# A change to a kernel

A Trainium2 kernel in raw Bass. Each change is traced through the code before it is run; then its result is given, and at the end why.

## The inputs

From the reference program:

~~~python
D_MODEL = 1024
BATCH = 1
SEQ = 2048
DEPTH = 1
C_CONV = 512
CONV_WIDTH = 31
N_HEADS = 8
HEAD_DIM = 64
H_IDX = 8
D_IDX = 64
TOPK_MAX = 256
Q_BLOCK = 128
D_FF = 2816
N_BRANCH = 2
RMS_EPS = 1e-6
LN_EPS = 1e-5
IN_SIZES = (2 * C_CONV, N_HEADS * HEAD_DIM, HEAD_DIM, HEAD_DIM, H_IDX * D_IDX, D_IDX, H_IDX, N_BRANCH * D_MODEL)
N_IN = 2 * C_CONV + N_HEADS * HEAD_DIM + 2 * HEAD_DIM + H_IDX * D_IDX + D_IDX + H_IDX + N_BRANCH * D_MODEL
kernel_name = "hybrid_conformer_conv_dsa_gated_block"
_drawn_inputs = setup_inputs
def setup_inputs(seed: int = 0) -> dict:
    key = jax.random.key(seed)
    ks = jax.random.split(key, 20)
    f32 = jnp.float32
    def nrm(k, shape, fan_in):
        return jax.random.normal(k, shape, f32) * (fan_in ** -0.5)
    def gain(k, shape):
        return 1.0 + 0.02 * jax.random.normal(k, shape, f32)
    return {
        "x": jax.random.normal(ks[0], (BATCH, SEQ, D_MODEL), f32),
        "norm_mix": gain(ks[1], (DEPTH, D_MODEL)),
        "w_in": nrm(ks[2], (DEPTH, D_MODEL, N_IN), D_MODEL),
        "b_gate": 0.02 * jax.random.normal(ks[3], (DEPTH, N_BRANCH * D_MODEL), f32),
        "conv_w": nrm(ks[4], (DEPTH, CONV_WIDTH, C_CONV), CONV_WIDTH),
        "conv_b": 0.02 * jax.random.normal(ks[5], (DEPTH, C_CONV), f32),
        "conv_ln_g": gain(ks[6], (DEPTH, C_CONV)),
        "conv_ln_b": 0.02 * jax.random.normal(ks[7], (DEPTH, C_CONV), f32),
        "w_conv_out": nrm(ks[8], (DEPTH, C_CONV, D_MODEL), C_CONV),
        "w_attn_out": nrm(ks[9], (DEPTH, N_HEADS * HEAD_DIM, D_MODEL), N_HEADS * HEAD_DIM),
        "w_out": nrm(ks[10], (DEPTH, D_MODEL, D_MODEL), D_MODEL),
        "norm_ffn": gain(ks[11], (DEPTH, D_MODEL)),
        "w_ffn_gate": nrm(ks[12], (DEPTH, D_MODEL, D_FF), D_MODEL),
        "w_ffn_up": nrm(ks[13], (DEPTH, D_MODEL, D_FF), D_MODEL),
        "w_ffn_down": nrm(ks[14], (DEPTH, D_FF, D_MODEL), D_FF),
        "norm_final": gain(ks[15], (D_MODEL,)),
    }
def setup_inputs(seed=0):
    import zlib
    import numpy as np
    out = dict(_drawn_inputs(seed))
    spreads = {}
    factors = {'b_gate': 8.0,
     'conv_b': 4.221,
     'conv_ln_g': 6.853,
     'conv_ln_b': 8.0,
     'norm_ffn': 4.074,
     'norm_final': 2.862}
    for name, (base, spread) in spreads.items():
        noise = np.random.default_rng([zlib.crc32(name.encode()), seed]).standard_normal(out[name].shape)
        drawn = base * np.exp(spread * noise) if base else spread * noise
        out[name] = __import__('jax').numpy.asarray(drawn.astype(out[name].dtype))
    for name, factor in factors.items():
        out[name] = (out[name] * factor).astype(out[name].dtype)
    return out
~~~

## The kernel

This version passes the check below. Parts that the changes do not touch are left out, as marked.

~~~python
import concourse.bass as bass
from concourse import mybir
from concourse.bass import ds
from contextlib import ExitStack
def build_block(nc, A):
    f32, f32r = mybir.dt.float32, mybir.dt.float32r
    ALU, ACT, AX = mybir.AluOpType, mybir.ActivationFunctionType, mybir.AxisListType
    P = 128
    SEQ, D = A["x"].shape[1], A["x"].shape[2]
    CC = A["conv_b"].shape[1]
    TAPS = A["conv_w"].shape[1]
    DFF = A["w_ffn_gate"].shape[2]
    HEADS, DH, TOPK = 8, 64, 256
    RMS_EPS, LN_EPS = 1e-6, 1e-5
    ROWS = 512
    GROUPS = SEQ // ROWS
    RT = ROWS // P
    KD = D // P
    KC = CC // P
    NF = DFF // P
    PARTS = [8, 8, 6]
    assert sum(PARTS) == NF
    ROUNDS = TOPK // 8
    MARK = -3.0e38
    MASKED = -3.0e37
    BIG = 1.0e30
    COL_A, COL_GT = 0, CC
    COL_Q = 2 * CC
    COL_KV = COL_Q + HEADS * DH
    COL_QI = COL_KV + 2 * DH
    COL_KIWI = COL_QI + HEADS * DH
    COL_GA = COL_KIWI + DH + HEADS
    COL_GB = COL_GA + D
    N_CONV, N_Q, N_GATE, N_CO = 2 * KC, 2 * HEADS * DH // P, KD, KC
    A_CONV, A_Q = 0, N_CONV
    A_KV = A_Q + N_Q
    A_KIWI = A_KV + 1
    A_GB = A_KIWI + 1
    A_GA = A_GB + N_GATE
    A_CO = A_GA + N_GATE
    LEN = {"A": A_CO + N_CO, "C": HEADS * DH // P + KD, "F": 3 * NF}
    ORDER = [("A", 0), ("C", 0)]
# ... lines 43 to 45 left out
    BASE, TOTAL = {}, 0
    for ph in ORDER:
        BASE[ph] = TOTAL
        TOTAL += LEN[ph[0]]
        assert LEN[ph[0]] % 2 == 0
    def blocks(g):
        return range(RT * g, RT * g + RT)
    def picks(b):
        return (b + 1) * P > TOPK
    def units(b):
        n = (b + 1) * P
        return [(s, min(512, n - s)) for s in range(0, n, 512)]
    IDX_UNITS = [sum(HEADS * len(units(b)) for b in blocks(g) if picks(b)) for g in range(GROUPS)]
    PICKED = [sum(picks(b) for b in blocks(g)) for g in range(GROUPS)]
    x_v = A["x"][0].rearrange("(t p) d -> p t d", p=P)
    out_v = A["out"][0].rearrange("(t p) d -> p t d", p=P)
    win_v = A["w_in"][0].rearrange("(k p) n -> p k n", p=P)
    wco_v = A["w_conv_out"][0].rearrange("(k p) n -> p k n", p=P)
    wao_v = A["w_attn_out"][0].rearrange("(k p) n -> p k n", p=P)
# ... lines 65 to 68 left out
    gb_dram = nc.dram_tensor("gate_b_scratch", (GROUPS, P, KD, ROWS), f32, kind="Internal").ap()
    ma_dram = nc.dram_tensor("conv_branch_scratch", (GROUPS, P, KD, ROWS), f32, kind="Internal").ap()
    x1_dram = nc.dram_tensor("x1_scratch", (GROUPS, P, RT, D), f32, kind="Internal").ap()
    qs_dram = nc.dram_tensor("q_scratch", (GROUPS, P, HEADS, ROWS), f32, kind="Internal").ap()
    ctx = ExitStack()
    with ctx:
        def sb(name, shape, dt):
            return ctx.enter_context(nc.sbuf_tensor(name, shape, dt))
        def region(first, second):
            with nc.sbuf_tensor(*first) as a:
                pass
            return a, sb(*second)
        def sem(name):
            return ctx.enter_context(nc.semaphore(name))
        attn, HT = region(("attn", [P, 2 * KD * ROWS], f32), ("HT", [P, 2, KD, ROWS], f32r))
        att = attn[:, 0:4 * ROWS].rearrange("p (j n) -> p j n", j=4)
        rsb = attn[:, 4 * ROWS:4 * ROWS + 2 * P].rearrange("p (s n) -> p s n", s=2)
        bcs = attn[:, 4 * ROWS + 2 * P:4 * ROWS + 4 * P].rearrange("p (s n) -> p s n", s=2)
        probs, HF = region(("probs", [P, 2, 2, SEQ], f32), ("HF", [P, 2, KD, ROWS], f32r))
        XR, QS = region(("XR", [P, RT, D], f32), ("QS", [P, HEADS, ROWS], f32r))
        QI = sb("QI", [P, HEADS, ROWS], f32r)
        M = QI[:, :, :].rearrange("p (m a) n -> p m (a n)", m=2)
        ATS = QI[:, :, :].rearrange("p (m a) n -> p m a n", m=2)
        KH = sb("KH", [P, SEQ], f32r)
        KL = sb("KL", [P, SEQ], f32r)
        IH = sb("IH", [P, SEQ], f32r)
        IL = sb("IL", [P, SEQ], f32r)
        VV = sb("VV", [P, 2, SEQ // P, DH], f32r)
        WH = sb("WH", [P, 2, 1024], f32r)
        WL = sb("WL", [P, 2, 1024], f32r)
        RAW = sb("RAW", [P, 2, 1024], f32)
        TMP, PT = region(("TMP", [P, 4, 512], f32), ("PT", [P, 2, 2, 512], f32r))
        W = sb("W", [P, KC * (ROWS + TAPS - 1) + KC * ROWS + KD * ROWS], f32)
        XT = W[:, 0:RT * D].rearrange("p (t d) -> p t d", t=RT)
        XN = W[:, RT * D:(RT + 2) * D].rearrange("p (t d) -> p t d", t=2)
        W_USED = (RT + 2) * D
        GW = ROWS + TAPS - 1
        GLU = W[:, 0:KC * GW].rearrange("p (c n) -> p c n", c=KC)
        ACC = W[:, KC * GW:KC * GW + KC * ROWS].rearrange("p (c n) -> p c n", c=KC)
        SGA = W[:, KC * GW + KC * ROWS:].rearrange("p (c n) -> p c n", c=KD)
        SC = W[:, 0:RT * SEQ].rearrange("p (t n) -> p t n", t=RT)
        GB = W[:, 0:KD * ROWS].rearrange("p (c n) -> p c n", c=KD)
        MA = W[:, KD * ROWS:2 * KD * ROWS].rearrange("p (c n) -> p c n", c=KD)
        HIST = sb("HIST", [P, KC, TAPS - 1], f32)
# ... lines 113 to 123 left out
        ssq = sb("ssq", [P, 4, 8], f32)
# ... lines 125 to 128 left out
        PS = ctx.enter_context(nc.psum_tensor("PS", [P, 8, 512], f32))
        V_MIX, V_FFN, V_BG, V_CB, V_LG, V_LB = 0, 8, 16, 32, 36, 40
        w_in_slot = [sem("w_arrived0"), sem("w_arrived1")]
        w_hi, w_lo, w_used = sem("w_hi"), sem("w_lo"), sem("w_used")
# ... lines 133 to 144 left out
        qs_out, qs_in = sem("qs_out"), sem("qs_in")
# ... lines 146 to 151 left out
        gm_in, mg_sum, mg_hi, mg_ready = sem("gates_in"), sem("merged_sum"), sem("merged_hi"), sem("merged_ready")
        xr_in, wo_psum, x1_done, x1_out = sem("xr_in"), sem("wo_psum"), sem("x1_done"), sem("x1_out")
        x1_in, sg_done, up_done, h_prod, h_hi, h_ready = sem("x1_in"), sem("silu_done"), sem("up_copied"), sem("h_product"), sem("h_hi"), sem("h_ready")
        y_copied, y_added = sem("y_copied"), sem("y_added")
        gain_in, f_ssq, f_rstd, f_scaled, f_gained, y_out = sem("gain_in"), sem("f_ssq"), sem("f_rstd"), sem("f_scaled"), sem("f_gained"), sem("y_out")
        def s_bank(b, head):
            return 2 * (head % 2) if len(units(b)) <= 2 else 0
        def halves(b):
            mid = min(b + 1, 2 * ((b + 3) // 4))
            return [(0, mid), (mid, b + 1)]
        PT_END = []
# ... lines 163 to 165 left out
        def att_j(j):
            return att[:, j, 0:ROWS]
        block = ctx.enter_context(nc.Block())
        @block.sync
        def _(sp):
            def load(c, slot, dst, src):
                if not isinstance(c, int) or c >= 2:
                    sp.wait_ge(w_lo, c - 1)
                sp.dma_start(dst, src).then_inc(w_in_slot[slot], 16)
            def cols(slot, k):
                return RAW[:, slot, :].rearrange("p (k n) -> p k n", k=k)
            for ph, g in ORDER:
                c0 = BASE[ph, g]
                if ph == "A":
                    for c in range(KC):
                        load(c0 + 2 * c, 0, cols(0, KD), win_v[:, :, COL_GT + P * c:COL_GT + P * (c + 1)])
                        load(c0 + 2 * c + 1, 1, cols(1, KD), win_v[:, :, COL_A + P * c:COL_A + P * (c + 1)])
                    for col, at, n in ((COL_Q, A_Q, 4), (COL_QI, A_Q + 4, 4)):
                        with sp.Fori(0, n // 2) as i:
                            for u in range(2):
                                load(c0 + at + u + 2 * i, u, cols(u, KD), win_v[:, :, ds(col + P * u + 2 * P * i, P)])
                    load(c0 + A_KV, 0, cols(0, KD), win_v[:, :, COL_KV:COL_KV + P])
                    load(c0 + A_KIWI, 1, cols(1, KD), win_v[:, :, COL_KIWI:COL_KIWI + P])
                    for col, at in ((COL_GB, A_GB), (COL_GA, A_GA)):
                        with sp.Fori(0, KD // 2) as i:
                            for u in range(2):
                                load(c0 + at + u + 2 * i, u, cols(u, KD), win_v[:, :, ds(col + P * u + 2 * P * i, P)])
                    with sp.Fori(0, N_CO // 2) as i:
                        for u in range(2):
                            load(c0 + A_CO + u + 2 * i, u, cols(u, KC), wco_v[:, :, ds(2 * P * u + 4 * P * i, 2 * P)])
                elif ph == "C":
                    with sp.Fori(0, KC // 2) as i:
                        for u in range(2):
                            load(c0 + u + 2 * i, u, cols(u, KC), wao_v[:, :, ds(2 * P * u + 4 * P * i, 2 * P)])
                    with sp.Fori(0, KD // 2) as i:
                        for u in range(2):
                            load(c0 + KC + u + 2 * i, u, cols(u, 1), wout_v[:, ds(u + 2 * i, 1), :])
                else:
                    f0 = 0
                    for n in PARTS:
                        with sp.Fori(0, n) as i:
                            load(c0 + 2 * i, 0, cols(0, KD), wg_v[:, :, ds(f0 * P + P * i, P)])
                            load(c0 + 2 * i + 1, 1, cols(1, KD), wu_v[:, :, ds(f0 * P + P * i, P)])
                        c0 += 2 * n
                        for j in range(n):
                            load(c0 + j, (c0 + j) % 2, cols((c0 + j) % 2, 1), wd_v[:, f0 + j:f0 + j + 1, :])
                        c0 += n
                        f0 += n
            for s in range(2):
                sp.wait_ge(gb_out[s], 16 * GROUPS * KD // 2)
                sp.wait_ge(ma_out[s], 16 * GROUPS * KD // 2)
            sp.wait_ge(x1_out, 16 * GROUPS)
            sp.wait_ge(qs_out, 16 * (GROUPS - 1))
            sp.wait_ge(y_out, 16 * GROUPS)
        @block.gpsimd
        def _(pool):
            steps = [0]
            def chained(ins):
                steps[0] += 1
                ins.then_inc(gstep, 1)
                pool.wait_ge(gstep, steps[0])
            def lo(c, slot):
                pool.wait_ge(w_hi, c + 1)
                nc.gpsimd.tensor_tensor(out=WL[:, slot, :], in0=RAW[:, slot, :], in1=WH[:, slot, :].bitcast(f32),
                                        op=ALU.subtract).then_inc(w_lo, 1)
            def lo_run(c0, n):
                with pool.Fori(0, n // 2) as i:
                    for u in range(2):
                        lo(c0 + u + 2 * i, u)
# ... lines 235 to 244 left out
            def hidden(n, base_h, up_to):
                pass
            h_done = 0
            y_done = 0
            for ph, g in ORDER:
# ... lines 250 to 253 left out
                for n in PARTS:
                    base_h = h_done
                    def product(j):
                        s = j % 2
                        pool.wait_ge(sg_done, base_h + j + 1)
                        pool.wait_ge(up_done, base_h + j + 1)
                        nc.gpsimd.tensor_tensor(out=TMP[:, s, :], in0=TMP[:, s, :], in1=TMP[:, 2 + s, :],
                                                op=ALU.mult).then_inc(h_prod, 1)
                    def h_lo(j):
                        pool.wait_ge(h_hi, base_h + j + 1)
                        nc.gpsimd.tensor_tensor(out=HT[:, 1, j, :], in0=TMP[:, j % 2, :], in1=HT[:, 0, j, :].bitcast(f32),
                                                op=ALU.subtract).then_inc(h_ready, 1)
                    for j in range(n):
                        lo(c0 + 2 * j, 0)
                        lo(c0 + 2 * j + 1, 1)
                        if j >= 1:
                            product(j - 1)
                            h_lo(j - 1)
                    c0 += 2 * n
                    lo(c0, c0 % 2)
                    lo(c0 + 1, (c0 + 1) % 2)
                    product(n - 1)
                    h_lo(n - 1)
                    h_done += n
                    for j in range(2, n):
                        lo(c0 + j, (c0 + j) % 2)
                    c0 += n
                    if n == PARTS[0]:
                        pool.wait_ge(x1_in, 16 * (g + 1))
                    for i in range(2 * RT):
                        t, half = RT - 1 - i // 2, i % 2
                        pool.wait_ge(y_copied, y_done + 1)
                        if y_done >= 1:
                            pool.wait_ge(y_added, y_done)
                        xr = XR[:, t, 512 * half:512 * half + 512]
                        nc.gpsimd.tensor_tensor(out=xr, in0=xr, in1=TMP[:, y_done % 4, :], op=ALU.add).then_inc(y_added, 1)
                        y_done += 1
                pool.wait_ge(f_ssq, RT * (g + 1))
                ms, y, t, hf = (ssq[:, i, 4:8] for i in range(4))
                chained(nc.gpsimd.tensor_scalar(ms, ssq[:, 3, 0:4], 1.0 / D, RMS_EPS, ALU.mult, ALU.add))
                chained(nc.gpsimd.memset(hf, -0.5))
                chained(nc.gpsimd.tensor_tensor(out=y, in0=ms, in1=hf, op=ALU.pow))
                chained(nc.gpsimd.tensor_tensor(out=t, in0=y, in1=y, op=ALU.mult))
                chained(nc.gpsimd.tensor_tensor(out=t, in0=t, in1=ms, op=ALU.mult))
                chained(nc.gpsimd.tensor_scalar(t, t, -0.5, 1.5, ALU.mult, ALU.add))
                nc.gpsimd.tensor_tensor(out=y, in0=y, in1=t, op=ALU.mult).then_inc(f_rstd, 1)
                pool.wait_ge(gain_in, 16 * (g + 1))
                for t in range(RT):
                    pool.wait_ge(f_scaled, RT * g + t + 1)
                    nc.gpsimd.tensor_tensor(out=XR[:, t, :], in0=XR[:, t, :], in1=TMP[:, 0:2, :].rearrange("p a n -> p (a n)"),
                                            op=ALU.mult).then_inc(f_gained, 1)
        @block.scalar
        def _(act):
            def hi(c, slot):
                if isinstance(c, int) and c >= TOTAL:
                    return
                half = (c // 2 if isinstance(c, int) else None)
                act.wait_ge(w_in_slot[slot], hi_wait(c, slot))
                if not isinstance(c, int) or c >= 2:
                    act.wait_ge(w_used, c - 1)
                nc.scalar.activation(WH[:, slot, :], RAW[:, slot, :], ACT.Copy).then_inc(w_hi, 1)
            def hi_wait(c, slot):
                return (c - slot) * 8 + 16
            def used(c):
                act.wait_ge(w_used, c + 1)
            act.dma_start(vrow[V_MIX:V_MIX + 8, :], A["norm_mix"][0].rearrange("(k p) -> k p", p=P)).then_inc(consts_in, 16)
            act.dma_start(vrow[V_FFN:V_FFN + 8, :], A["norm_ffn"][0].rearrange("(k p) -> k p", p=P)).then_inc(consts_in, 16)
# ... lines 321 to 325 left out
            N_CONSTS = 7
            n_step = [0]
            def row_ssq(t, src, dst, done):
                nc.scalar.activation(PS[:, 2 * t:2 * t + 2, :].rearrange("p a n -> p (a n)"), src, ACT.Square, accum_out=dst).then_inc(done, 1)
            idx_done, head_done, pt_done, pair_done, h_done, y_done = 0, 0, 0, 0, 0, 0
            norms = 0
            def norm_rows(src, free_waits):
                nonlocal norms
                for t in range(RT):
                    row_ssq(t, src[:, t, :], ssq[:, 0, t:t + 1], ssq_done)
                act.wait_ge(sqrt_done, 2 * norms + 1)
                nc.scalar.activation(ssq[:, 2, 0:4], ssq[:, 1, 0:4], ACT.Sqrt).then_inc(sqrt_done, 1)
                act.wait_ge(rstd_done, norms + 1)
                for t in range(RT):
                    if norms * RT + t >= 2:
                        act.wait_ge(xn_used, norms * RT + t - 1)
                    nc.scalar.activation(XN[:, t % 2, :], src[:, t, :], ACT.Copy,
                                         scale=ssq[:, 2, t:t + 1]).then_inc(xn_ready, 1)
                norms += 1
            def transposed_hi(dst, vec, n):
# ... lines 346 to 351 left out
            for ph, g in ORDER:
                c0 = BASE[ph, g]
                if ph == "A":
# ... lines 355 to 447 left out
                    if g > 0:
                        act.wait_ge(q_free, 4 + (N_Q + 2) * (g + 1))
                        act.dma_start(qs_dram[g], QS[:, :, :].bitcast(f32)).then_inc(qs_out, 16)
                    for b in blocks(g):
                        if not picks(b):
                            continue
                        for h in range(HEADS):
                            for s, w in units(b):
# ... lines 456 to 458 left out
                                nc.scalar.activation(TMP[:, idx_done % 4, 0:w], PS[:, idx_done % 8, 0:w], ACT.Relu,
                                                     scale=DH ** -0.5).then_inc(idx_relu, 1)
                                idx_done += 1
                elif ph == "C":
                    if g > 0:
                        act.wait_ge(y_out, 16 * g)
                        act.wait_ge(qs_out, 16 * g)
                        act.dma_start(QS[:, :, :].bitcast(f32), qs_dram[g]).then_inc(qs_in, 16)
                    def evacuate(lo_t, hi_t):
                        nonlocal pt_done
                        for t2 in range(lo_t, hi_t, 2):
                            w = min(2, hi_t - t2) * 2 * P
                            s = pt_done % 2
                            act.wait_ge(pt_psum, pt_done + 1)
                            if pt_done >= 2:
                                act.wait_ge(pt_used, pt_done - 1)
                            nc.scalar.activation(PT[:, s, 0, 0:w], PS[:, 4 + s, 0:w], ACT.Copy).then_inc(pt_hi, 1)
                            pt_done += 1
                    def weigh(n):
# ... lines 478 to 533 left out
                else:
                    if g < GROUPS - 1:
                        act.wait_ge(qs_out, 16 * (g + 1))
                    act.wait_ge(x1_out, 16 * (g + 1))
                    if g == 0 or True:
                        act.dma_start(XR[:, :, :], x1_dram[g]).then_inc(x1_in, 16)
                    if g < GROUPS - 1:
                        act.wait_ge(idx_sum, sum(IDX_UNITS[:g + 2]))
                    for n in PARTS:
                        base_h = h_done
                        def h_hi_part(j):
                            act.wait_ge(h_prod, base_h + j + 1)
                            nc.scalar.activation(HT[:, 0, j, :], TMP[:, j % 2, :], ACT.Copy).then_inc(h_hi, 1)
                        if y_done:
                            act.wait_ge(y_added, y_done)
                        for j in range(n):
                            s = j % 2
                            used(c0 + 2 * j)
                            if j >= 2:
                                act.wait_ge(h_ready, base_h + j - 1)
                            nc.scalar.activation(TMP[:, s, :], PS[:, 0, :], ACT.Silu).then_inc(sg_done, 1)
                            hi(c0 + 2 * j + 2, 0)
                            used(c0 + 2 * j + 1)
                            nc.scalar.activation(TMP[:, 2 + s, :], PS[:, 1, :], ACT.Copy).then_inc(up_done, 1)
                            hi(c0 + 2 * j + 3, 1)
                            if j >= 1:
                                h_hi_part(j - 1)
                        c0 += 2 * n
                        h_hi_part(n - 1)
                        h_done += n
                        for j in range(n):
                            used(c0 + j)
                            hi(c0 + j + 2, (c0 + j) % 2)
                            if j == 0:
                                act.wait_ge(h_ready, h_done)
                        c0 += n
                        for i in range(2 * RT):
                            t, half = RT - 1 - i // 2, i % 2
                            if i >= 4:
                                act.wait_ge(y_added, y_done - 3)
                            nc.scalar.activation(TMP[:, y_done % 4, :], PS[:, 2 * t + half, :], ACT.Copy).then_inc(y_copied, 1)
                            y_done += 1
                    act.wait_ge(y_added, y_done)
                    act.dma_start(TMP[:, 0:2, :].rearrange("p a n -> p (a n)"),
                                  A["norm_final"].rearrange("(a n) -> a n", a=1).to_broadcast([P, D])).then_inc(gain_in, 16)
                    for t in range(RT):
                        row_ssq(t, XR[:, t, :], ssq[:, 3, t:t + 1], f_ssq)
                    act.wait_ge(f_rstd, g + 1)
                    for t in range(RT):
                        nc.scalar.activation(XR[:, t, :], XR[:, t, :], ACT.Copy, scale=ssq[:, 1, 4 + t:5 + t]).then_inc(f_scaled, 1)
                    act.wait_ge(f_gained, RT * (g + 1))
                    act.dma_start(out_v[:, RT * g:RT * g + RT, :], XR[:, :, :]).then_inc(y_out, 16)
        @block.vector
        def _(dve):
            steps = [0]
            def chained(ins):
                steps[0] += 1
                ins.then_inc(dstep, 1)
                dve.wait_ge(dstep, steps[0])
            norms = 0
            idx_done, picked, head_done, pt_done, pair_done, conv_n, masks = 0, 0, 0, 0, 0, 0, 0
            def rstd_rows():
                nonlocal norms
                dve.wait_ge(ssq_done, RT * (norms + 1))
                ms, y, t = ssq[:, 1, 0:4], ssq[:, 2, 0:4], ssq[:, 3, 4:8]
                if norms == 0 or True:
                    nc.vector.tensor_scalar(ms, ssq[:, 0, 0:4], 1.0 / D, RMS_EPS, ALU.mult, ALU.add).then_inc(sqrt_done, 1)
                dve.wait_ge(sqrt_done, 2 * norms + 2)
                newton(ms, y, t2rows, rstd_done)
                norms += 1
            t2rows = m8[:, 0:4]
            def newton(ms, y, t, done):
                chained(nc.vector.reciprocal(y, y))
                chained(nc.vector.tensor_tensor(out=t, in0=y, in1=y, op=ALU.mult))
                chained(nc.vector.tensor_tensor(out=t, in0=t, in1=ms, op=ALU.mult))
                chained(nc.vector.tensor_scalar(t, t, -0.5, 1.5, ALU.mult, ALU.add))
                nc.vector.tensor_tensor(out=y, in0=y, in1=t, op=ALU.mult).then_inc(done, 1)
            def transposed_lo(dst, vec, n):
                for k in range(KD):
                    dve.wait_ge(t_hi, n * KD + k + 1)
                    nc.vector.scalar_tensor_tensor(out=dst[:, 1, k, :], in0=PS[:, k, :], scalar=vcol[:, vec + k:vec + k + 1],
                                                   in1=dst[:, 0, k, :].bitcast(f32), op0=ALU.mult,
                                                   op1=ALU.subtract).then_inc(t_ready, 1)
# ... lines 617 to 638 left out
            for ph, g in ORDER:
# ... lines 640 to 747 left out
                elif ph == "C":
# ... lines 749 to 759 left out
                    def evacuate(lo_t, hi_t):
                        nonlocal pt_done
                        for t2 in range(lo_t, hi_t, 2):
                            w = min(2, hi_t - t2) * 2 * P
                            s = pt_done % 2
                            dve.wait_ge(pt_hi, pt_done + 1)
                            nc.vector.tensor_tensor(out=PT[:, s, 1, 0:w], in0=PS[:, 4 + s, 0:w], in1=PT[:, s, 0, 0:w].bitcast(f32),
                                                    op=ALU.subtract).then_inc(pt_ready, 1)
                            pt_done += 1
# ... lines 769 to 826 left out
                    dve.wait_ge(xr_in, 16 * (g + 1))
                    dve.wait_ge(w_used, c0 + LEN["C"])
                    for t in range(RT):
                        nc.vector.tensor_tensor(out=XR[:, t, :], in0=PS[:, 2 * t:2 * t + 2, :].rearrange("p a n -> p (a n)"),
                                                in1=XR[:, t, :], op=ALU.add).then_inc(x1_done, 1)
                    rstd_rows()
                    transposed_lo(HF, V_FFN, 2 * g + 1)
        @block.tensor
        def _(pe):
            mm = nc.tensor.matmul
            def rows_t(n):
                for t in range(RT):
# ... lines 839 to 841 left out
                    ins.then_inc(xn_used, 1)
            def col_chunk(c, slot, bank, src, ready=None, ready_at=0):
                pe.wait_ge(w_lo, c + 1)
                for k in range(KD):
                    if ready is not None:
                        pe.wait_ge(ready, ready_at + k + 1)
                    wh, wl = WH[:, slot, k * P:(k + 1) * P], WL[:, slot, k * P:(k + 1) * P]
                    mm(PS[:, bank, :], wh, src[:, 0, k, :], start=k == 0, stop=False)
                    mm(PS[:, bank, :], wh, src[:, 1, k, :], start=False, stop=False)
                    ins = mm(PS[:, bank, :], wl, src[:, 0, k, :], start=False, stop=k == KD - 1)
                ins.then_inc(w_used, 1)
            def half_chunk(c, slot, banks, src, ready=None, ready_at=0):
                pe.wait_ge(w_lo, c + 1)
                for e in range(2):
                    for k in range(KC):
# ... lines 857 to 861 left out
                        mm(o, WH[:, slot, at], src(1, k), start=False, stop=False)
                        ins = mm(o, WL[:, slot, at], src(0, k), start=False, stop=k == KC - 1)
                ins.then_inc(w_used, 1)
            def row_chunk(c, slot, src, k, first, last, order):
                pe.wait_ge(w_lo, c + 1)
                for t in order:
                    for part in range(2):
                        lhs = src[:, part, k, t * P:(t + 1) * P]
                        for wt in ((WH, WL) if part == 0 else (WH,)):
                            for half in range(2):
                                ins = mm(PS[:, 2 * t + half, :], lhs, wt[:, slot, half * 512:(half + 1) * 512],
                                         start=first and part == 0 and wt is WH, stop=last and part == 1)
                ins.then_inc(w_used, 1)
            pe.wait_ge(consts_pool, 1)
            pe.wait_ge(consts_in, 16 * 7)
            nc.tensor.transpose(PS[:, 0, 0:44], vrow[:, :], ident[0:44, 0:44])
# ... lines 878 to 882 left out
            for ph, g in ORDER:
# ... lines 884 to 944 left out
                elif ph == "C":
                    if g > 0:
                        pe.wait_ge(qs_in, 16 * g)
                    if g == 0:
                        pe.wait_ge(idx_relu, IDX_UNITS[0])
                        pe.wait_ge(identr_ready, 1)
                    else:
                        pe.wait_ge(f_ssq, RT * g)
                    def transposed_pv(n, b, lo_t, hi_t):
                        nonlocal pt_done
                        pr = n % 2
                        tiles = list(range(lo_t, hi_t, 2))
                        pe.wait_ge(exp_done, 2 * (n + 1))
                        def values(i, at):
                            t2 = tiles[i]
                            s = at % 2
                            pe.wait_ge(pt_ready, at + 1)
                            for k in range(t2, min(t2 + 2, b + 1)):
                                o = PS[:, 6 + pr, 0:2 * P]
                                vh, vl = VV[:, 0, k, :], VV[:, 1, k, :]
                                ph_, pl_ = PT[:, s, 0, (k - t2) * 2 * P:(k - t2 + 1) * 2 * P], PT[:, s, 1, (k - t2) * 2 * P:(k - t2 + 1) * 2 * P]
                                mm(o[0:DH, :], vh, ph_, start=k == 0, stop=False)
                                mm(o[0:DH, :], vh, pl_, start=False, stop=False)
                                ins = mm(o[0:DH, :], vl, ph_, start=False, stop=k == b)
                            ins.then_inc(pt_used, 1)
                        base = pt_done
                        for i, t2 in enumerate(tiles):
                            s = pt_done % 2
                            if pt_done >= 2:
                                pe.wait_ge(pt_ready, pt_done - 1)
                            for k in range(t2, min(t2 + 2, b + 1)):
                                for e in range(2):
                                    at = (2 * (k - t2) + e) * P
                                    ins = nc.tensor.transpose(PS[:, 4 + s, at:at + P], probs[:, pr, e, k * P:(k + 1) * P], ident[:, :])
                            ins.then_inc(pt_psum, 1)
                            pt_done += 1
                            if i >= 1:
                                values(i - 1, base + i - 1)
                        if tiles:
                            values(len(tiles) - 1, base + len(tiles) - 1)
                    def finish(n):
                        pr = n % 2
                        pe.wait_ge(rsb_ready, 2 * n + 2)
                        mm(PS[:, 6 + pr, 2 * P:3 * P], rsb[:, pr, :], ident[:, :], start=True, stop=True).then_inc(pv_psum, 1)
# ... lines 989 to 1034 left out
                else:
                    if g < GROUPS - 1:
                        pe.wait_ge(idx_relu, sum(IDX_UNITS[:g + 2]))
                    pe.wait_ge(t_ready, KD * (2 * g + 2))
                    for n in PARTS:
                        if part_done:
                            pe.wait_ge(y_copied, 2 * RT * part_done)
                        for j in range(n):
                            if h_done + j >= 1:
                                pe.wait_ge(sg_done, h_done + j)
                            col_chunk(c0 + 2 * j, 0, 0, HF)
                            if h_done + j >= 1:
                                pe.wait_ge(up_done, h_done + j)
                            col_chunk(c0 + 2 * j + 1, 1, 1, HF)
                        c0 += 2 * n
                        for j in range(n):
                            pe.wait_ge(h_ready, h_done + j + 1)
                            if j == 0:
                                pe.wait_ge(up_done, h_done + n)
                            row_chunk(c0 + j, (c0 + j) % 2, HT, j, j == 0, j == n - 1, range(RT - 1, -1, -1))
                        c0 += n
                        h_done += n
                        part_done += 1
_INS = ["x", "norm_mix", "w_in", "b_gate", "conv_w", "conv_b", "conv_ln_g", "conv_ln_b", "w_conv_out", "w_attn_out",
        "w_out", "norm_ffn", "w_ffn_gate", "w_ffn_up", "w_ffn_down", "norm_final"]
def kernel(**inputs):
    import numpy as np
    import concourse.bacc as bacc
    from concourse.bass_utils import run_bass_kernel_spmd
    nc = bacc.Bacc("TRN2", target_bir_lowering=False, num_devices=1)
    arrays, aps = {}, {}
    for name in _INS:
        a = np.ascontiguousarray(inputs[name])
        arrays[f"in_{name}"] = a
        aps[name] = nc.dram_tensor(f"in_{name}", a.shape, mybir.dt.from_np(a.dtype), kind="ExternalInput").ap()
    aps["out"] = nc.dram_tensor("out_0", arrays["in_x"].shape, mybir.dt.float32, kind="ExternalOutput").ap()
    build_block(nc, aps)
    r = run_bass_kernel_spmd(nc, [arrays], core_ids=[0])
    return r.results[0]["out_0"]
~~~

## The check

Each version is built for the chip and then run in the instruction-level simulator with its race detector on. The run must end, and the outputs must be finite and agree with the reference within bounds. A version can fail by a data race, a semaphore race, a deadlock, NaN or inf, wrong values, a read of memory that it has not written, or a refusal by the build. The simulator fills memory that was never written with NaN and refuses most reads of bytes that still belong to an earlier tile.

## Change 1, to the kernel above

~~~diff
--- before.py
+++ after.py
@@ -81,12 +81,14 @@
         def sem(name):
             return ctx.enter_context(nc.semaphore(name))
         attn, HT = region(("attn", [P, 2 * KD * ROWS], f32), ("HT", [P, 2, KD, ROWS], f32r))
+        GAIN = attn[:, 6 * ROWS:8 * ROWS]
+        NY = attn[:, KD * ROWS:2 * KD * ROWS].rearrange("p (t d) -> p t d", t=RT)
         att = attn[:, 0:4 * ROWS].rearrange("p (j n) -> p j n", j=4)
         rsb = attn[:, 4 * ROWS:4 * ROWS + 2 * P].rearrange("p (s n) -> p s n", s=2)
         bcs = attn[:, 4 * ROWS + 2 * P:4 * ROWS + 4 * P].rearrange("p (s n) -> p s n", s=2)
         probs, HF = region(("probs", [P, 2, 2, SEQ], f32), ("HF", [P, 2, KD, ROWS], f32r))
         XR, QS = region(("XR", [P, RT, D], f32), ("QS", [P, HEADS, ROWS], f32r))
-        QI = sb("QI", [P, HEADS, ROWS], f32r)
+        YS, QI = region(("YS", [P, RT, D], f32), ("QI", [P, HEADS, ROWS], f32r))
         M = QI[:, :, :].rearrange("p (m a) n -> p m (a n)", m=2)
         ATS = QI[:, :, :].rearrange("p (m a) n -> p m a n", m=2)
         KH = sb("KH", [P, SEQ], f32r)
@@ -152,7 +154,7 @@
         gm_in, mg_sum, mg_hi, mg_ready = sem("gates_in"), sem("merged_sum"), sem("merged_hi"), sem("merged_ready")
         xr_in, wo_psum, x1_done, x1_out = sem("xr_in"), sem("wo_psum"), sem("x1_done"), sem("x1_out")
         x1_in, sg_done, up_done, h_prod, h_hi, h_ready = sem("x1_in"), sem("silu_done"), sem("up_copied"), sem("h_product"), sem("h_hi"), sem("h_ready")
-        y_copied, y_added = sem("y_copied"), sem("y_added")
+        y_psum, y_copied, y_added, ny_done = sem("y_psum"), sem("y_copied"), sem("y_added"), sem("ny_done")
         gain_in, f_ssq, f_rstd, f_scaled, f_gained, y_out = sem("gain_in"), sem("f_ssq"), sem("f_rstd"), sem("f_scaled"), sem("f_gained"), sem("y_out")
         def s_bank(b, head):
             return 2 * (head % 2) if len(units(b)) <= 2 else 0
@@ -174,6 +176,10 @@
                 sp.dma_start(dst, src).then_inc(w_in_slot[slot], 16)
             def cols(slot, k):
                 return RAW[:, slot, :].rearrange("p (k n) -> p k n", k=k)
+            def store_rows(g):
+                for i, t in enumerate(range(RT - 1, -1, -1)):
+                    sp.wait_ge(f_gained, RT * g + i + 1)
+                    sp.dma_start(out_v[:, RT * g + t, :], NY[:, t, :]).then_inc(y_out, 16)
             for ph, g in ORDER:
                 c0 = BASE[ph, g]
                 if ph == "A":
@@ -194,9 +200,10 @@
                         for u in range(2):
                             load(c0 + A_CO + u + 2 * i, u, cols(u, KC), wco_v[:, :, ds(2 * P * u + 4 * P * i, 2 * P)])
                 elif ph == "C":
-                    with sp.Fori(0, KC // 2) as i:
-                        for u in range(2):
-                            load(c0 + u + 2 * i, u, cols(u, KC), wao_v[:, :, ds(2 * P * u + 4 * P * i, 2 * P)])
+                    for q in range(KC):
+                        load(c0 + q, q % 2, cols(q % 2, KC), wao_v[:, :, 2 * P * q:2 * P * (q + 1)])
+                        if q == 1 and g > 0:
+                            store_rows(g - 1)
                     with sp.Fori(0, KD // 2) as i:
                         for u in range(2):
                             load(c0 + KC + u + 2 * i, u, cols(u, 1), wout_v[:, ds(u + 2 * i, 1), :])
@@ -207,16 +214,21 @@
                             load(c0 + 2 * i, 0, cols(0, KD), wg_v[:, :, ds(f0 * P + P * i, P)])
                             load(c0 + 2 * i + 1, 1, cols(1, KD), wu_v[:, :, ds(f0 * P + P * i, P)])
                         c0 += 2 * n
+                        if f0 + n == NF:
+                            sp.wait_ge(w_used, c0 - 2 * n)
+                            sp.dma_start(GAIN, A["norm_final"].rearrange("(a n) -> a n", a=1).to_broadcast([P, D])).then_inc(gain_in, 16)
                         for j in range(n):
                             load(c0 + j, (c0 + j) % 2, cols((c0 + j) % 2, 1), wd_v[:, f0 + j:f0 + j + 1, :])
                         c0 += n
                         f0 += n
+                    if g == GROUPS - 1:
+                        store_rows(g)
             for s in range(2):
                 sp.wait_ge(gb_out[s], 16 * GROUPS * KD // 2)
                 sp.wait_ge(ma_out[s], 16 * GROUPS * KD // 2)
             sp.wait_ge(x1_out, 16 * GROUPS)
             sp.wait_ge(qs_out, 16 * (GROUPS - 1))
-            sp.wait_ge(y_out, 16 * GROUPS)
+            sp.wait_ge(y_out, 16 * RT * GROUPS)
         @block.gpsimd
         def _(pool):
             steps = [0]
@@ -263,31 +275,41 @@
                         pool.wait_ge(h_hi, base_h + j + 1)
                         nc.gpsimd.tensor_tensor(out=HT[:, 1, j, :], in0=TMP[:, j % 2, :], in1=HT[:, 0, j, :].bitcast(f32),
                                                 op=ALU.subtract).then_inc(h_ready, 1)
+                    def add_row(i):
+                        t, half = RT - 1 - i // 2, i % 2
+                        pool.wait_ge(y_copied, y_done // 2 + i // 2 + 1)
+                        xr = XR[:, t, 512 * half:512 * half + 512]
+                        nc.gpsimd.tensor_tensor(out=xr, in0=xr, in1=YS[:, t, 512 * half:512 * half + 512],
+                                                op=ALU.add).then_inc(y_added, 1)
+                    last_part = c0 + 3 * n == BASE[ph, g] + LEN["F"]
+                    if c0 == BASE[ph, g]:
+                        lo(c0, 0)
+                        lo(c0 + 1, 1)
                     for j in range(n):
-                        lo(c0 + 2 * j, 0)
-                        lo(c0 + 2 * j + 1, 1)
+                        lo(c0 + 2 * j + 2, 0)
                         if j >= 1:
-                            product(j - 1)
                             h_lo(j - 1)
+                        lo(c0 + 2 * j + 3, 1)
+                        product(j)
+                    to_add = 2 * RT if c0 > BASE[ph, g] else 0
                     c0 += 2 * n
-                    lo(c0, c0 % 2)
-                    lo(c0 + 1, (c0 + 1) % 2)
-                    product(n - 1)
-                    h_lo(n - 1)
+                    added = 0
+                    for j in range(n):
+                        if not (last_part and j >= n - 2):
+                            lo(c0 + j + 2, (c0 + j) % 2)
+                        if j == 0:
+                            h_lo(n - 1)
+                            if to_add:
+                                pool.wait_ge(x1_in, 16 * (g + 1))
+                        else:
+                            upto = min(to_add, -(-to_add * j // (n - 2)))
+                            while added < upto:
+                                add_row(added)
+                                added += 1
+                    if to_add:
+                        y_done += to_add
                     h_done += n
-                    for j in range(2, n):
-                        lo(c0 + j, (c0 + j) % 2)
                     c0 += n
-                    if n == PARTS[0]:
-                        pool.wait_ge(x1_in, 16 * (g + 1))
-                    for i in range(2 * RT):
-                        t, half = RT - 1 - i // 2, i % 2
-                        pool.wait_ge(y_copied, y_done + 1)
-                        if y_done >= 1:
-                            pool.wait_ge(y_added, y_done)
-                        xr = XR[:, t, 512 * half:512 * half + 512]
-                        nc.gpsimd.tensor_tensor(out=xr, in0=xr, in1=TMP[:, y_done % 4, :], op=ALU.add).then_inc(y_added, 1)
-                        y_done += 1
                 pool.wait_ge(f_ssq, RT * (g + 1))
                 ms, y, t, hf = (ssq[:, i, 4:8] for i in range(4))
                 chained(nc.gpsimd.tensor_scalar(ms, ssq[:, 3, 0:4], 1.0 / D, RMS_EPS, ALU.mult, ALU.add))
@@ -296,12 +318,11 @@
                 chained(nc.gpsimd.tensor_tensor(out=t, in0=y, in1=y, op=ALU.mult))
                 chained(nc.gpsimd.tensor_tensor(out=t, in0=t, in1=ms, op=ALU.mult))
                 chained(nc.gpsimd.tensor_scalar(t, t, -0.5, 1.5, ALU.mult, ALU.add))
-                nc.gpsimd.tensor_tensor(out=y, in0=y, in1=t, op=ALU.mult).then_inc(f_rstd, 1)
+                chained(nc.gpsimd.tensor_tensor(out=y, in0=y, in1=t, op=ALU.mult))
                 pool.wait_ge(gain_in, 16 * (g + 1))
-                for t in range(RT):
-                    pool.wait_ge(f_scaled, RT * g + t + 1)
-                    nc.gpsimd.tensor_tensor(out=XR[:, t, :], in0=XR[:, t, :], in1=TMP[:, 0:2, :].rearrange("p a n -> p (a n)"),
-                                            op=ALU.mult).then_inc(f_gained, 1)
+                for i, t in enumerate(range(RT - 1, -1, -1)):
+                    chained(nc.gpsimd.tensor_scalar(NY[:, t, :], NY[:, t, :], y[:, t:t + 1], None, ALU.mult))
+                    nc.gpsimd.tensor_tensor(out=NY[:, t, :], in0=NY[:, t, :], in1=GAIN, op=ALU.mult).then_inc(f_gained, 1)
         @block.scalar
         def _(act):
             def hi(c, slot):
@@ -328,7 +349,7 @@
             def row_ssq(t, src, dst, done):
                 nc.scalar.activation(PS[:, 2 * t:2 * t + 2, :].rearrange("p a n -> p (a n)"), src, ACT.Square, accum_out=dst).then_inc(done, 1)
             idx_done, head_done, pt_done, pair_done, h_done, y_done = 0, 0, 0, 0, 0, 0
-            norms = 0
+            norms, parts = 0, 0
             def norm_rows(src, free_waits):
                 nonlocal norms
                 for t in range(RT):
@@ -460,10 +481,6 @@
                                                      scale=DH ** -0.5).then_inc(idx_relu, 1)
                                 idx_done += 1
                 elif ph == "C":
-                    if g > 0:
-                        act.wait_ge(y_out, 16 * g)
-                        act.wait_ge(qs_out, 16 * g)
-                        act.dma_start(QS[:, :, :].bitcast(f32), qs_dram[g]).then_inc(qs_in, 16)
                     def evacuate(lo_t, hi_t):
                         nonlocal pt_done
                         for t2 in range(lo_t, hi_t, 2):
@@ -544,45 +561,51 @@
                         def h_hi_part(j):
                             act.wait_ge(h_prod, base_h + j + 1)
                             nc.scalar.activation(HT[:, 0, j, :], TMP[:, j % 2, :], ACT.Copy).then_inc(h_hi, 1)
-                        if y_done:
-                            act.wait_ge(y_added, y_done)
+                        last_part = c0 + 3 * n == BASE[ph, g] + LEN["F"]
                         for j in range(n):
                             s = j % 2
                             used(c0 + 2 * j)
+                            hi(c0 + 2 * j + 2, 0)
                             if j >= 2:
                                 act.wait_ge(h_ready, base_h + j - 1)
-                            nc.scalar.activation(TMP[:, s, :], PS[:, 0, :], ACT.Silu).then_inc(sg_done, 1)
-                            hi(c0 + 2 * j + 2, 0)
-                            used(c0 + 2 * j + 1)
-                            nc.scalar.activation(TMP[:, 2 + s, :], PS[:, 1, :], ACT.Copy).then_inc(up_done, 1)
-                            hi(c0 + 2 * j + 3, 1)
+                            nc.scalar.activation(TMP[:, s, :], PS[:, 6, :], ACT.Silu).then_inc(sg_done, 1)
                             if j >= 1:
                                 h_hi_part(j - 1)
+                            used(c0 + 2 * j + 1)
+                            hi(c0 + 2 * j + 3, 1)
+                            nc.scalar.activation(TMP[:, 2 + s, :], PS[:, 7, :], ACT.Copy).then_inc(up_done, 1)
                         c0 += 2 * n
-                        h_hi_part(n - 1)
                         h_done += n
-                        for j in range(n):
+                        for j in range(n - 1):
                             used(c0 + j)
                             hi(c0 + j + 2, (c0 + j) % 2)
                             if j == 0:
-                                act.wait_ge(h_ready, h_done)
+                                h_hi_part(n - 1)
+                        if last_part:
+                            hi(c0 + n + 1, 1)
+                        if not last_part:
+                            if y_done:
+                                act.wait_ge(y_added, 2 * y_done)
+                            for i, t in enumerate(range(RT - 1, -1, -1)):
+                                if i < RT - 1:
+                                    act.wait_ge(y_psum, (RT - 1) * parts + i + 1)
+                                else:
+                                    used(c0 + n - 1)
+                                    hi(c0 + n + 1, 1)
+                                nc.scalar.activation(YS[:, t, :], PS[:, 2 * t:2 * t + 2, :].rearrange("p a n -> p (a n)"),
+                                                     ACT.Copy).then_inc(y_copied, 1)
+                                y_done += 1
+                        parts += 1
                         c0 += n
-                        for i in range(2 * RT):
-                            t, half = RT - 1 - i // 2, i % 2
-                            if i >= 4:
-                                act.wait_ge(y_added, y_done - 3)
-                            nc.scalar.activation(TMP[:, y_done % 4, :], PS[:, 2 * t + half, :], ACT.Copy).then_inc(y_copied, 1)
-                            y_done += 1
-                    act.wait_ge(y_added, y_done)
-                    act.dma_start(TMP[:, 0:2, :].rearrange("p a n -> p (a n)"),
-                                  A["norm_final"].rearrange("(a n) -> a n", a=1).to_broadcast([P, D])).then_inc(gain_in, 16)
-                    for t in range(RT):
-                        row_ssq(t, XR[:, t, :], ssq[:, 3, t:t + 1], f_ssq)
-                    act.wait_ge(f_rstd, g + 1)
-                    for t in range(RT):
-                        nc.scalar.activation(XR[:, t, :], XR[:, t, :], ACT.Copy, scale=ssq[:, 1, 4 + t:5 + t]).then_inc(f_scaled, 1)
-                    act.wait_ge(f_gained, RT * (g + 1))
-                    act.dma_start(out_v[:, RT * g:RT * g + RT, :], XR[:, :, :]).then_inc(y_out, 16)
+                    for i, t in enumerate(range(RT - 1, -1, -1)):
+                        act.wait_ge(ny_done, RT * g + i + 1)
+                        if i == RT - 1 and g < GROUPS - 1:
+                            act.dma_start(QS[:, :, :].bitcast(f32), qs_dram[g + 1]).then_inc(qs_in, 16)
+                        if i:
+                            act.wait_ge(f_ssq, RT * g + i)
+                        nc.scalar.activation(TMP[:, 0:2, :].rearrange("p a n -> p (a n)"), NY[:, t, :], ACT.Square,
+                                             accum_out=ssq[:, 3, t:t + 1]).then_inc(f_ssq, 1)
+                    act.wait_ge(f_ssq, RT * (g + 1))
         @block.vector
         def _(dve):
             steps = [0]
@@ -831,6 +854,15 @@
                                                 in1=XR[:, t, :], op=ALU.add).then_inc(x1_done, 1)
                     rstd_rows()
                     transposed_lo(HF, V_FFN, 2 * g + 1)
+                else:
+                    dve.wait_ge(y_added, 2 * RT * (len(PARTS) - 1) * (g + 1))
+                    for i, t in enumerate(range(RT - 1, -1, -1)):
+                        if i == 0:
+                            dve.wait_ge(y_psum, (RT - 1) * (len(PARTS) * (g + 1) - 1) + 1)
+                        else:
+                            dve.wait_ge(w_used, c0 + LEN["F"])
+                        nc.vector.tensor_tensor(out=NY[:, t, :], in0=PS[:, 2 * t:2 * t + 2, :].rearrange("p a n -> p (a n)"),
+                                                in1=XR[:, t, :], op=ALU.add).then_inc(ny_done, 1)
         @block.tensor
         def _(pe):
             mm = nc.tensor.matmul
@@ -862,15 +894,19 @@
                         mm(o, WH[:, slot, at], src(1, k), start=False, stop=False)
                         ins = mm(o, WL[:, slot, at], src(0, k), start=False, stop=k == KC - 1)
                 ins.then_inc(w_used, 1)
-            def row_chunk(c, slot, src, k, first, last, order):
+            def row_chunk(c, slot, src, k, first, last, order, row_done=None, before=None):
                 pe.wait_ge(w_lo, c + 1)
                 for t in order:
+                    if before is not None and t in before:
+                        pe.wait_ge(*before[t])
                     for part in range(2):
                         lhs = src[:, part, k, t * P:(t + 1) * P]
                         for wt in ((WH, WL) if part == 0 else (WH,)):
                             for half in range(2):
                                 ins = mm(PS[:, 2 * t + half, :], lhs, wt[:, slot, half * 512:(half + 1) * 512],
                                          start=first and part == 0 and wt is WH, stop=last and part == 1)
+                    if row_done is not None and t != order[-1]:
+                        ins.then_inc(row_done, 1)
                 ins.then_inc(w_used, 1)
             pe.wait_ge(consts_pool, 1)
             pe.wait_ge(consts_in, 16 * 7)
@@ -949,7 +985,7 @@
                         pe.wait_ge(idx_relu, IDX_UNITS[0])
                         pe.wait_ge(identr_ready, 1)
                     else:
-                        pe.wait_ge(f_ssq, RT * g)
+                        pe.wait_ge(ny_done, RT * g)
                     def transposed_pv(n, b, lo_t, hi_t):
                         nonlocal pt_done
                         pr = n % 2
@@ -1036,25 +1072,26 @@
                     if g < GROUPS - 1:
                         pe.wait_ge(idx_relu, sum(IDX_UNITS[:g + 2]))
                     pe.wait_ge(t_ready, KD * (2 * g + 2))
-                    for n in PARTS:
-                        if part_done:
-                            pe.wait_ge(y_copied, 2 * RT * part_done)
+                    for p, n in enumerate(PARTS):
                         for j in range(n):
                             if h_done + j >= 1:
                                 pe.wait_ge(sg_done, h_done + j)
-                            col_chunk(c0 + 2 * j, 0, 0, HF)
+                            if p and j == 0:
+                                pe.wait_ge(y_copied, RT * ((len(PARTS) - 1) * g + p - 1) + 1)
+                            col_chunk(c0 + 2 * j, 0, 6, HF)
                             if h_done + j >= 1:
                                 pe.wait_ge(up_done, h_done + j)
-                            col_chunk(c0 + 2 * j + 1, 1, 1, HF)
+                            col_chunk(c0 + 2 * j + 1, 1, 7, HF)
                         c0 += 2 * n
+                        if p:
+                            pe.wait_ge(y_copied, RT * ((len(PARTS) - 1) * g + p))
                         for j in range(n):
                             pe.wait_ge(h_ready, h_done + j + 1)
-                            if j == 0:
-                                pe.wait_ge(up_done, h_done + n)
-                            row_chunk(c0 + j, (c0 + j) % 2, HT, j, j == 0, j == n - 1, range(RT - 1, -1, -1))
+                            row_chunk(c0 + j, (c0 + j) % 2, HT, j, j == 0, j == n - 1,
+                                      range(RT) if j == 0 else range(RT - 1, -1, -1),
+                                      y_psum if j == n - 1 else None, {RT - 1: (up_done, h_done + n)} if j == 0 else None)
                         c0 += n
                         h_done += n
-                        part_done += 1
 _INS = ["x", "norm_mix", "w_in", "b_gate", "conv_w", "conv_b", "conv_ln_g", "conv_ln_b", "w_conv_out", "w_attn_out",
         "w_out", "norm_ffn", "w_ffn_gate", "w_ffn_up", "w_ffn_down", "norm_final"]
 def kernel(**inputs):
~~~

### Trace

1. The hunks, in diff order.
- `GAIN` = attn columns 3072..4095. `NY` = attn columns 4096..8191. `YS` shares `QI`'s bytes (16 KiB each).
- New semaphores `y_psum` and `ny_done`.
- SP: `store_rows` writes `NY` to `out_v` (`y_out` +16 per row), static `wao_v` loads, the `GAIN` load (`gain_in`), final `y_out` count 64 per group.
- Pool: `lo` reordered, `add_row` from `YS`, norm scale and gain on `NY`.
- ACT, phase C: the `y_out`, `qs_out` waits and the QS load are removed.
- ACT, phase F: gate/up in banks 6 and 7, row copies to `YS`, squares into `TMP`, QS load for g+1.
- DVE: a new F branch writes `NY`.
- PE: `row_done`, `before`, new banks, `ny_done` wait in C.

2. Do `GAIN` and `NY` hit live `HT` data? `HT[:,0,k]` is column 512k and `HT[:,1,k]` is 4096+512k. The last part has n=6, so it uses k=0..5, columns 0..3071 and 4096..7167. `GAIN` is `HT[:,0,6:8]`, last used in part 1. SP waits `w_used >= c0 - 2 * n`, which covers every chunk of part 1. `NY[:,3]` is 7168..8191, that is `HT[:,1,6:8]`, also idle. `NY[:,2]`, `[1]` and `[0]` overlap live slices, but DVE waits `w_used >= c0 + LEN["F"]` before them. Within the group both are safe.

3. `y_psum` arithmetic. The last row chunk of a part runs t=3,2,1,0 and increments for the first three, so 3 per part. ACT waits 3*parts+i+1: 1,2,3 then 4,5,6. DVE for g=0 waits 3*2+1=7, t=3 of part 2. For g=3 it is 3*11+1=34. PE completes matmuls in program order, so both halves of banks 6 and 7 are done. The numbers agree.

4. PSUM banks. In part 1, PE writes bank 6 after `y_copied >= 1`, the t=3 copy of banks 6 and 7; for p=2 it waits 5. Row chunk 0 goes t=0..3, after `y_copied` 4 (p=1) or 8 (p=2), and before t=3 it waits `up_done >= h_done+n`, so bank 7 is drained; bank 6 was drained earlier on ACT. For p=0, the `idx_relu` wait (for the last group, `t_ready`) covers all eight banks. C(g) waits `ny_done >= 4g`. DVE reading 6,7 while PE writes 4,5 is on different banks. No collision.

5. Is there a deadlock in the column loop? Pool at j does `lo(2j+2)`, `h_lo(j-1)`, `lo(2j+3)`, `product(j)`. ACT at j does `hi(2j+2)`, silu, `h_hi_part(j-1)`, `hi(2j+3)`, up copy. `h_hi_part(j-1)` needs `product(j-1)`, finished one trip earlier; the silu at j needs `h_lo(j-2)`, which Pool reaches at trip j-1. At the tail, ACT performs `h_hi_part(n-1)` after `hi(c0+2)`, matching Pool's `lo(c0+2)` then `h_lo(n-1)`. The two queues fit.

6. Row tail, n=8, part 1. Pool's totals are 2,3,4,6,7,8 at j=1..6. ACT waits `y_added >= 8` after its `hi(c0+8)`; Pool has eight adds after `lo(c0+8)` and only then needs `hi(c0+9)`, which ACT issues after that wait. For n=6 totals are 2,4,6,8. The last part skips Pool's final two `lo` calls, leaving them to the next phase. `hi(c0+n+1,1)` waits for `w_used`, and c0+n+1 is odd. Hence no cycle.

7. `TMP` and `YS` reuse. Silu at j waits for `h_lo(j-2)`; the up copy follows `h_prod` for j-1. At a new part's start, `used` of the last row chunk implies all `h_ready`. The second round of XR adds is ordered by `y_added` 8, then `y_copied` 5, then Pool. `YS` is read up to `y_added` 16(g+1), for which DVE waits before its later C work. `build_mask` lines are not shown, so its exact place stays unseen.

8. QS load. `qs_dram[g+1]` follows ACT's `qs_out >= 16*(g+1)`, and XR is last read by DVE, covered by `ny_done >= 4g+4`. PE in C(g+1) waits `qs_in >= 16*(g+1)`. Ordered.

9. Pool finish. `f_ssq` at 4(g+1) covers ACT's squares of `NY`; `y` is chained before use, the in-place scale is chained before the gain, and `GAIN` is guarded by `gain_in`. Operands are all SBUF. Row order t=3..0 matches `store_rows`, since SP waits 4g+i+1.

10. SP placement. `store_rows(g-1)` comes after C's first two loads. ACT's F tail needs exactly those for its `hi` calls, so `f_gained` is reachable.

11. Who waits for the `NY` store to finish reading before those bytes are written again? The store is an SP DMA: `sp.dma_start(out_v[:, RT * g + t, :], NY[:, t, :]).then_inc(y_out, 16)`. Printed `y_out` waits in the new version: only `sp.wait_ge(y_out, 16 * RT * GROUPS)` at the end. The former `act.wait_ge(y_out, 16 * g)` is deleted.

12. Among the later writers: Pool in F(g+1) runs `out=HT[:, 1, j, :]`, columns 4096+512j, and DVE writes `NY` itself in F(g+1). For g=0, `NY[:,0]` (4096..5119) is being stored while `HT[:,1,0]` and `HT[:,1,1]` later take those columns. `f_gained` orders only the store's start. Could later SP loads close it? Their `w_in_slot` increments report their own data. The Trainium skill's DMA page says completion is not FIFO per issuing engine and that only the full completion semaphore shows a DMA has finished. The chain from weight loads to Pool therefore does not include these stores. ORDER and some phase A and C lines are left out; an unseen wait on `y_out` cannot be ruled out, but an unchanged multiple of 16 per group would no longer cover four stores.

13. Is elapsed time a cover? The rewrite comes much later, so values would likely come out right, but a race detector working from semaphores sees DMA read against engine write with no edge. The base code splits `w_in_slot`, `gb_out` and `ma_out` in two and waits `x1_out` before reuse, which suggests DMA completion is meant to be tracked explicitly.

14. Weighing: banks, counts, queue cycles and operands hold up. The one open edge is the output store's read of `NY` against the next write of `HT[:,1]`, after the `y_out` wait was dropped. The forecast is a data race; the remaining doubt is a hidden wait or a detector that takes one queue's DMAs as ordered.

Verdict before the run: it fails with a data race (chance of passing: 36 in 100).

### Result

The version passed the check.

## Why change 1 passed

A near version deadlocked:

~~~text
DeadlockException: Deadlock detected!
simulate(): machine quiescent with 9 timeline(s) still parked — deadlock:
  Core 0: ACT waits for PL, PL waits for ACT.
  The program has branches, so an instruction said to be still to come may never run.
  Core 0: ACT is stuck at I-4093 (EventSemaphore, just before kernel.py:595): y_added (Sem185) is 7 and must be >= 8. PL I-1557 (TensorTensor, kernel.py:282) would add 1, but comes 1 instruction after I-1555, where PL is stuck; 56 more instructions would add to it.
[cut]
~~~

From that version to this one:

~~~diff
--- before.py
+++ after.py
@@ -303,5 +303,5 @@
                                 pool.wait_ge(x1_in, 16 * (g + 1))
                         else:
-                            upto = -(-to_add * j // (n - 1))
+                            upto = min(to_add, -(-to_add * j // (n - 2)))
                             while added < upto:
                                 add_row(added)
~~~

The easiest place to break is the row tail of a part. ACT waits `act.wait_ge(y_added, 2 * y_done)` and only later issues `hi(c0 + n + 1, 1)`. Pool needs that `w_hi` for its `lo` at j = n-1, so all eight adds must come before it. `upto = min(to_add, -(-to_add * j // (n - 2)))` gives 2, 3, 4, 6, 7, 8 for n=8 at j=1..6; `min` holds it at 8 for j=7.

The near version's divisor `n - 1` gives 2, 3, 4, 5, 6, 7 by j=6. Pool then enters `lo(c0 + 9, ...)` one add short. The message fits: ACT has `y_added` at 7, needs 8, and the missing TensorTensor comes after PL's stuck I-1555, likely that `lo`'s wait. The code and message decide this.

For the `NY` store, the printed order is indirect. Later SP loads follow it, and ACT waits their full `w_in_slot` counts before `hi`; Pool's `HT` writes in F(g+1) follow those. The Trainium skill's DMA page says a semaphore increment lands only after every earlier write from that SDMA engine. Store and loads are 128 partitions wide, hence k=16, so full counts cover the store. That the simulator credits this same chain is likely; the message does not show it.

On a chip. No chip run of this version is shown, and a pass in the simulator leaves that open.

The trace in hindsight. Step 12 went wrong. It asked "Could later SP loads close it?" and answered that the chain from weight loads to Pool "does not include these stores". It took the page's statement that completion is not FIFO per issuing engine as final. That page's example is a k=1 DMA after a k=16 one; its rule about the strongly ordered increment was not applied. The shapes are printed: `NY[:, t, :]` and `RAW` both have 128 partitions, and `store_rows(g - 1)` sits before the loads for q=2 and q=3. `act.wait_ge(w_in_slot[slot], hi_wait(c, slot))` demands the full count.

Step 11 was right that no printed `y_out` wait remains before the end, but that absence does not prove a missing order. Step 13 inferred intent from split semaphores, which is no evidence of a race. Its claim that a race detector would see no edge did not hold either, since the run reported no race. Step 14 built the forecast on these steps.

Step 6 recounts correctly and does close the deadlock risk that the near version shows.

To carry over. When a DMA's own completion wait is removed, check whether a later DMA of the same queue on the same SDMA engines, with k no smaller and its full count awaited, comes before the bytes are reused. When adds are spread over a loop of handshakes, count them at the trip before the one whose wait depends on them.
